# A change to a kernel

A Trainium2 kernel in Tile. Each change is traced through the code before it is run; then its result is given, and at the end why.

## The reference

~~~python
import math
import jax, jax.numpy as jnp
from jax import lax
import numpy as np
D_MODEL = 2048
BATCH = 1
SEQ = 512
DEPTH = 1
CHUNK = 64
N_META = 16
D_RWKV = 1024
RWKV_HEAD = 64
N_RWKV_HEADS = D_RWKV // RWKV_HEAD
D_DECAY_LORA = 64
D_AAA_LORA = 64
D_CONV = 1024
CONV_GROUP = 64
CONV_WIDTH = 3
RMS_EPS = 1e-6
LNX_EPS = 64e-5
RW_COLS = 4 * D_RWKV + D_DECAY_LORA + D_AAA_LORA
CV_COLS = 4 * D_CONV
IN_COLS = RW_COLS + CV_COLS
D_MIX = D_RWKV + D_CONV
kernel_name = "hymba_rwkv7_shortconv_block"
def _rmsnorm(x, g):
    xf = x.astype(jnp.float32)
    y = xf * lax.rsqrt(jnp.mean(xf * xf, axis=-1, keepdims=True) + RMS_EPS)
    return (y * g.astype(jnp.float32)).astype(x.dtype)
def _rwkv7_recurrence(r, decay, k, v, kk, b):
    bsz, L, H, N = r.shape
    xs = tuple(jnp.moveaxis(t.astype(jnp.float32), 1, 0) for t in (r, decay, k, v, kk, b))
    def step(S, inp):
        r_t, w_t, k_t, v_t, kk_t, b_t = inp
        sa = jnp.einsum('bhvk,bhk->bhv', S, kk_t)
        S = (S * w_t[:, :, None, :]
             - sa[..., None] * b_t[:, :, None, :]
             + v_t[..., None] * k_t[:, :, None, :])
        y_t = jnp.einsum('bhvk,bhk->bhv', S, r_t)
        return S, y_t
    S0 = jnp.zeros((bsz, H, N, N), jnp.float32)
    S, y_meta = lax.scan(step, S0, tuple(t[:N_META] for t in xs))
    real = tuple(t[N_META:].reshape((-1, CHUNK) + t.shape[1:]) for t in xs)
    def chunk_step(S, chunk):
        return lax.scan(step, S, chunk)
    S, y_real = lax.scan(chunk_step, S, real)
    y = jnp.concatenate([y_meta, y_real.reshape((-1,) + y_real.shape[2:])], axis=0)
    return jnp.moveaxis(y, 0, 1).astype(r.dtype)
def _causal_depthwise_conv(u, w):
    C = u.shape[-1]
    return lax.conv_general_dilated(
        u, w[:, None, :].astype(u.dtype),
        window_strides=(1,), padding=[(CONV_WIDTH - 1, 0)],
        dimension_numbers=('NWC', 'WIO', 'NWC'),
        feature_group_count=C)
def setup_inputs(seed: int = 0) -> dict:
    key = jax.random.key(seed)
    ks = jax.random.split(key, 20)
    f32 = jnp.float32
    x = jax.random.normal(ks[0], (BATCH, SEQ, D_MODEL), f32)
    meta_tokens = jax.random.normal(ks[1], (N_META, D_MODEL), f32)
    norm_in_g = 1.0 + 0.05 * jax.random.normal(ks[2], (DEPTH, D_MODEL), f32)
    w_in = jax.random.normal(ks[3], (DEPTH, D_MODEL, IN_COLS), f32) * D_MODEL ** -0.5
    mu_shift = jax.random.uniform(ks[4], (DEPTH, RW_COLS), f32)
    w0 = jax.random.uniform(ks[5], (DEPTH, D_RWKV), f32, minval=-6.0, maxval=1.0)
    w_lora_up = jax.random.normal(ks[6], (DEPTH, D_DECAY_LORA, D_RWKV), f32) * D_DECAY_LORA ** -0.5
    a0 = 0.1 * jax.random.normal(ks[7], (DEPTH, D_RWKV), f32)
    a_lora_up = jax.random.normal(ks[8], (DEPTH, D_AAA_LORA, D_RWKV), f32) * D_AAA_LORA ** -0.5
    k_k = 0.85 + 0.05 * jax.random.normal(ks[9], (DEPTH, D_RWKV), f32)
    k_a = 1.0 + 0.05 * jax.random.normal(ks[10], (DEPTH, D_RWKV), f32)
    r_k = 0.1 * jax.random.normal(ks[11], (DEPTH, N_RWKV_HEADS, RWKV_HEAD), f32)
    lnx_g = 1.0 + 0.05 * jax.random.normal(ks[12], (DEPTH, D_RWKV), f32)
    lnx_b = 0.01 * jax.random.normal(ks[13], (DEPTH, D_RWKV), f32)
    conv_w = jax.random.normal(ks[14], (DEPTH, CONV_WIDTH, D_CONV), f32) * CONV_WIDTH ** -0.5
    w_out = jax.random.normal(ks[15], (DEPTH, D_MIX, D_MODEL), f32) * D_MIX ** -0.5
    norm_f_g = 1.0 + 0.05 * jax.random.normal(ks[16], (D_MODEL,), f32)
    return {"x": x, "meta_tokens": meta_tokens, "norm_in_g": norm_in_g, "w_in": w_in,
            "mu_shift": mu_shift, "w0": w0, "w_lora_up": w_lora_up, "a0": a0,
            "a_lora_up": a_lora_up, "k_k": k_k, "k_a": k_a, "r_k": r_k,
            "lnx_g": lnx_g, "lnx_b": lnx_b, "conv_w": conv_w, "w_out": w_out,
            "norm_f_g": norm_f_g}
def reference(x, meta_tokens, norm_in_g, w_in, mu_shift, w0, w_lora_up, a0, a_lora_up,
              k_k, k_a, r_k, lnx_g, lnx_b, conv_w, w_out, norm_f_g):
    bsz = x.shape[0]
    meta = jnp.broadcast_to(meta_tokens[None].astype(x.dtype), (bsz, N_META, D_MODEL))
    h_res = jnp.concatenate([meta, x], axis=1)
    L = h_res.shape[1]
    H, N = N_RWKV_HEADS, RWKV_HEAD
    for l in range(DEPTH):
        hn = _rmsnorm(h_res, norm_in_g[l])
        P = hn @ w_in[l]
        Pr, Pc = P[..., :RW_COLS], P[..., RW_COLS:]
        prev = jnp.pad(Pr[:, :-1], ((0, 0), (1, 0), (0, 0)))
        Pr = Pr + (prev - Pr) * mu_shift[l]
        r = Pr[..., 0 * D_RWKV:1 * D_RWKV]
        k = Pr[..., 1 * D_RWKV:2 * D_RWKV]
        v = Pr[..., 2 * D_RWKV:3 * D_RWKV]
        g_r = Pr[..., 3 * D_RWKV:4 * D_RWKV]
        wl = Pr[..., 4 * D_RWKV:4 * D_RWKV + D_DECAY_LORA]
        al = Pr[..., 4 * D_RWKV + D_DECAY_LORA:]
        w_raw = -jax.nn.softplus(-(w0[l] + jnp.tanh(wl) @ w_lora_up[l])) - 0.5
        decay = jnp.exp(-jnp.exp(w_raw.astype(jnp.float32)))
        a = jax.nn.sigmoid(a0[l] + al @ a_lora_up[l])
        kk = (k * k_k[l]).reshape(bsz, L, H, N)
        kk = kk / jnp.maximum(jnp.linalg.norm(kk.astype(jnp.float32), axis=-1, keepdims=True), 1e-12).astype(kk.dtype)
        k = k * (1.0 + (a - 1.0) * k_a[l])
        rh = r.reshape(bsz, L, H, N)
        kh = k.reshape(bsz, L, H, N)
        vh = v.reshape(bsz, L, H, N)
        ah = a.reshape(bsz, L, H, N)
        y = _rwkv7_recurrence(rh, decay.reshape(bsz, L, H, N), kh, vh, kk, kk * ah)
        yf = y.astype(jnp.float32)
        mean = jnp.mean(yf, axis=-1, keepdims=True)
        var = jnp.mean(jnp.square(yf - mean), axis=-1, keepdims=True)
        yn = ((yf - mean) * lax.rsqrt(var + LNX_EPS)).reshape(bsz, L, D_RWKV)
        yn = (yn * lnx_g[l] + lnx_b[l]).astype(x.dtype)
        bonus = jnp.sum(rh * kh * r_k[l], axis=-1, keepdims=True) * vh
        y_a = (yn + bonus.reshape(bsz, L, D_RWKV)) * jax.nn.silu(g_r)
        Bg = Pc[..., 0 * D_CONV:1 * D_CONV]
        Cg = Pc[..., 1 * D_CONV:2 * D_CONV]
        hc = Pc[..., 2 * D_CONV:3 * D_CONV]
        g_c = Pc[..., 3 * D_CONV:4 * D_CONV]
        y_b = Bg * _causal_depthwise_conv(Cg * hc, conv_w[l]) * jax.nn.silu(g_c)
        mix = jnp.concatenate([y_a, y_b], axis=-1)
        h_res = h_res + mix @ w_out[l]
    out = _rmsnorm(h_res, norm_f_g)
    return out[:, N_META:]
_drawn_inputs = setup_inputs
def setup_inputs(seed=0):
    import zlib
    import numpy as np
    out = dict(_drawn_inputs(seed))
    spreads = {}
    factors = {'w_lora_up': 3.754,
     'a0': 5.063,
     'k_k': 12.272,
     'k_a': 3.761,
     'lnx_g': 3.981,
     'lnx_b': 28.445}
    for name, (base, spread) in spreads.items():
        noise = np.random.default_rng([zlib.crc32(name.encode()), seed]).standard_normal(out[name].shape)
        drawn = base * np.exp(spread * noise) if base else spread * noise
        out[name] = __import__('jax').numpy.asarray(drawn.astype(out[name].dtype))
    for name, factor in factors.items():
        out[name] = (out[name] * factor).astype(out[name].dtype)
    return out
~~~

## The kernel

This version passes the check below. Parts that the changes do not touch are left out, as marked.

~~~python
from contextlib import ExitStack, nullcontext
import numpy as np
import concourse.bass as bass
import concourse.tile as tile
from concourse import mybir
from concourse._compat import with_exitstack
F32 = mybir.dt.float32
F32R = mybir.dt.float32r
AF = mybir.ActivationFunctionType
ALU = mybir.AluOpType
AX = mybir.AxisListType
PSUM = bass.MemoryType.PSUM
# ... lines 13 to 34 left out
FW = dict(
    evac=34, start=1062, lora=2200, gram=8000, gram_b=13500, gram2=5500, misc=2000, v=2000, vt=1000, solve=39000, solve_first=42000,
    tr=3200, lev=3000, cp=4200, out=1500, begin=22800, p=2900, u=2900, s=4800, last=3700, mix=2600,
# ... lines 38 to 60 left out
def hymba_kernel(ctx: ExitStack, tc: tile.TileContext, xt, xtok, front, w_in, w_out, pv, lup, cst, gf, out):
# ... lines 62 to 91 left out
    def column(j):
        what = plan[j][0]
        return {"B": 0, "gc": 0, "C": 16}.get(what, 64 if what in ("k", "v", "lora") else 80)
# ... lines 95 to 121 left out
    cq = ph2.enter_context(tc.tile_pool(name="cq", bufs=1, side="right", reuse_waits="tile"))
# ... lines 123 to 159 left out
    def view(tag, n):
# ... lines 161 to 163 left out
        }.get(tag, [P, 2, NCH, P])
# ... lines 165 to 359 left out
    def use(what, i, ps):
# ... lines 361 to 367 left out
        elif what in ("r", "g"):
            t = cq.tile([P, SEQ], F32, tag=f"r{i % 2}" if what == "r" else "g", name=f"{what}{i}")
            shift_real(ps, tile_of[what] + i, f"{what}{i}", t, HEAD if (what, i) == ("r", 0) else TAIL)
            if what == "g":
                gate(t, f"r{i}")
                later(14000, lambda: nc.sync.dma_start(gated[i], t))
# ... lines 374 to 401 left out
        else:
# ... lines 403 to 407 left out
            o = direct.get(8 + i, cv)
            nc.vector.scalar_tensor_tensor(out=o, in0=cv, scalar=0.5, in1=g, op0=ALU.mult, op1=ALU.mult)
            if o is cv:
                later(9000, lambda: nc.sync.dma_start(mixd[8 + i], cv))
# ... lines 412 to 483 left out
    def later(ns, fn, due=False):
        pending.append((clock[0] + ns, fn, due))
        pending.sort(key=lambda e: e[0])
    def run_pending(upto, due=False):
        k = 0
        while k < len(pending) and pending[k][0] <= upto:
            if due and not pending[k][2]:
# ... lines 491 to 534 left out
        return t.rearrange("p (c s) -> p c s", s=CH)
    def lora_up(i):
        raw = cq.tile([P, 2, P], F32, tag="lur", name=f"lur{i}")
        hi = cq.tile([P, 2, P], F32R, tag="luh", name=f"luh{i}")
        lo = cq.tile([P, 2, P], F32R, tag="lul", name=f"lul{i}")
        nc.sync.dma_start(raw, lup[i])
        nc.scalar.copy(hi, raw)
        nc.vector.tensor_tensor(out=lo, in0=raw, in1=hi.bitcast(F32), op=ALU.subtract)
        return hi, lo
    def split(t, name, n):
        hi = tr(f"{name}_h", F32R)[:, 0:n]
        lo = tr(f"{name}_l", F32R)[:, 0:n]
        nc.scalar.copy(hi, t)
        nc.vector.tensor_tensor(out=lo, in0=t, in1=hi.bitcast(F32), op=ALU.subtract)
        return hi, lo
    heads = [(h, slice(64 * h, 64 * h + 64), slice(64 - 64 * h, 128 - 64 * h)) for h in range(2)]
    place = [(i % 2) * 4 + i // 2 for i in range(NPAIR)]
    dd = keep.tile([P, NCH, NPAIR], F32, name="dd")
    def spot(i, row, rows_n, c0, cn, step, o, n):
        d = opd[i]
        return bass.AP(
            tensor=d.tensor, offset=d.offset + (c0 * P + row) * OPW + o, ap=[[OPW, rows_n], [step * P * OPW, cn], [1, n]]
        )
    def stash(i, src, o, n, row=0, rows_n=P, c0=0, cn=NCH, step=1):
        nc.sync.dma_start(spot(i, row, rows_n, c0, cn, step, o, n), src)
    def behind(dst, src):
        with tc.issue_after(state["dma"]):
            nc.sync.dma_start(dst, src)
    def stash_later(ns, *a):
        later(ns, lambda: stash(*a))
    part_k, part_r, half_r = [cq.tile([P, 32], F32, name=n) for n in ("part_k", "part_r", "half_r")]
    for t in (part_k, part_r, half_r):
        nc.gpsimd.memset(t, 0.0)
    def block_sums(x, name, o):
        n = x.shape[1]
        t = tr(f"{name}_t")[:, 0:n]
        nc.vector.transpose(t, x)
        nc.vector.tensor_reduce(
            out=o[:, 0 : n // 32], in_=t.rearrange("p (b s) -> p b s", s=32), op=ALU.add, axis=AX.X
        )
        return o
    def prepare(i):
        p = i % 2
        until("k", i)
        k = got["k", i]
        ar = cq.tile([P, NCH, 2, CH], F32, tag="ar", name=f"ar{i}")
        bk = cq.tile([P, NCH, 3, CH], F32, tag="bk", name=f"bk{i}")
        e1 = cq.tile([P, NCH, CH + 1], F32, tag="e1", name=f"e1{i}")
        up = lora_up(i)
        fill(FW["start"] if i else 6700)
        tz = low_rank(i, 0, up, hv[:, 0, i : i + 1], f"tz{i}", -1.0)
        ta = low_rank(i, 1, up, hv[:, 1, i : i + 1], f"ta{i}", 0.0)
        nc.gpsimd.tensor_scalar(out=tz, in0=tz, scalar1=1.0, scalar2=None, op0=ALU.add)
        cc = tr(f"cc{i}")
        nc.vector.tensor_tensor_scan(cc, smask.rearrange("p c s -> p (c s)"), tz, 0.0, op0=ALU.mult, op1=ALU.add)
        nc.gpsimd.memset(e1[:, :, 0:1], 1.0)
        nc.scalar.activation(e1[:, :, 1 : CH + 1], c3(cc), AF.Exp, scale=ALPHA)
        e2 = tr(f"e2{i}")
        nc.scalar.activation(e2, cc, AF.Exp, scale=-ALPHA)
        te = tr(f"te{i}")
        nc.vector.scalar_tensor_tensor(out=te, in0=ta, scalar=1.0, in1=e2, op0=ALU.add, op1=ALU.mult)
        nc.vector.scalar_tensor_tensor(
            out=bk[:, :, 1], in0=c3(k), scalar=hv[:, 2, i : i + 1], in1=c3(te), op0=ALU.mult, op1=ALU.mult
        )
        nc.gpsimd.tensor_scalar(
            out=ta, in0=ta, scalar1=hv[:, 3, i : i + 1], scalar2=hv[:, 4, i : i + 1], op0=ALU.mult, op1=ALU.add
        )
        nc.vector.scalar_tensor_tensor(
            out=ar[:, :, 0], in0=c3(k), scalar=col(V_KK, i), in1=e1[:, :, 0:CH], op0=ALU.mult, op1=ALU.mult
        )
        nc.vector.tensor_tensor(out=ta, in0=ta, in1=k, op=ALU.mult)
        nc.vector.tensor_tensor(out=bk[:, :, 0], in0=c3(ta), in1=c3(e2), op=ALU.mult)
        nc.scalar.copy(bk[64:128, :, 2], bk[64:128, :, 0])
        nc.gpsimd.tensor_copy(dd[:, :, place[i]], e1[:, :, CH])
        nc.gpsimd.memset(ar[:, 0, 1], 0.0)
        until("r", i)
        r = got["r", i]
        nc.vector.tensor_tensor(
            out=ar[:, 1:NCH, 1], in0=c3(r), in1=e1[:, 1:NCH, 1 : CH + 1], op=ALU.mult
        )
# ... lines 615 to 621 stand in the diff
            for h, hs, ho in heads:
                nc.tensor.matmul(
                    z[h][:, c - c0],
                    bk[hs, c, h : h + 2, :].rearrange("p a s -> p (a s)"),
                    ar[hs, c].rearrange("p a s -> p (a s)"),
                    start=True, stop=True,
                )
        def masked(z, c0, c1):
            with ahead():
                for h in range(2):
                    state["masked"] = nc.vector.tensor_tensor(
                        out=gt[:, h, c0:c1],
                        in0=z[h],
                        in1=gmask[:, h].unsqueeze(1).to_broadcast([P, c1 - c0, P]),
                        op=ALU.mult,
                    ).ins
        za = [pz.tile([P, 4, P], F32, tag="tz", name=f"g{i}_0_{h}") for h in range(2)]
        zc = [pi.tile([P, 4, P], F32, tag=("misc", "ser")[h], name=f"g{i}_4_{h}") for h in range(2)]
        ze = [pm.tile([P, 1, P], F32, tag="main", name=f"g{i}_8_{h}") for h in range(2)]
        blocks = [(za, 0, 4), (zc, 4, 8), (ze, 8, 9)]
        if i == 2:
            blocks = blocks[2:] + blocks[:2]
        for z, a, b in blocks:
            for c in range(a, b):
                gram(z, c, a)
        for z, a, b in blocks:
            masked(z, a, b)
        sq = tr(f"sq{i}")
        nc.scalar.activation(sq, k, AF.Square, scale=col(V_KK, i))
        with tc.issue_after(state["masked"]):
            ns = block_sums(sq, f"sq{i}", part_k)
            nt = cq.tile([P, 32], F32, tag="nst", name=f"nst{i}")
            nc.vector.transpose(nt, ns)
            bs = block_sums(r, f"rk{i}", part_r)
            for a in (32, 96):
                nc.vector.tensor_copy(half_r[a - 32 : a], bs[a : a + 32])
            nc.vector.tensor_tensor(out=bs[0:96], in0=bs[0:96], in1=half_r[0:96], op=ALU.add)
            bt_ = cq.tile([P, 32], F32, tag="bst", name=f"bst{i}")
            nc.vector.transpose(bt_, bs)
# ... lines 661 to 667 stand in the diff
            run_pending(float("inf"))
        bt = cq.tile([P, NCH - 1, 2, CH // 2, 2], F32, tag="bt", name=f"bt{i}")
        nc.scalar.copy(bk[0:64, 0 : NCH - 1, 2], bk[64:128, 0 : NCH - 1, 1])
        nc.scalar.copy(bk[64:128, 0 : NCH - 1, 0], bk[0:64, 0 : NCH - 1, 1])
        for a in range(2):
            nc.vector.transpose(bt[:, :, :, :, a], bk[:, 0 : NCH - 1, 2 * a].rearrange("p c (t s) -> p c t s", t=2))
        sg = dp.tile([SCR], F32, tag="sg", name=f"sg{i}")
        sx = scr_x[i % 2]
        def rows(t, h):
            return bass.AP(tensor=t.tensor, offset=t.offset + h * 4 * NCH * BLK, ap=[[CH, CH], [4 * BLK, NCH], [1, CH]])
        for h in range(2):
            for u in range(2):
                o = 64 * h + 32 * u
                behind(
                    bass.AP(tensor=sg.tensor, offset=sg.offset + (18 * h + u) * 1024, ap=[[32, 32], [2048, NCH], [1, 32]]),
                    gt[o : o + 32, 1 - h, :, 32 * u : 32 * u + 32],
                )
        behind(sn.rearrange("(p s) -> p s", s=32), nt)
        NB = 8 * NCH
        d = cq.tile([NB, 256], F32, tag="d", name=f"d{i}").rearrange("p (s t) -> p s t", t=16)
        stash_later(1500, i, ar.rearrange("p c a s -> p c (a s)"), O_AR, 2 * CH)
        for h, hs, ho in heads:
            stash_later(9500 + 2500 * h, i, gt[:, h], O_G + P * h, P)
        nd2 = cq.tile([NB, 2, 16], F32, tag="nd2", name=f"nd2{i}")
        nd = cq.tile([NB, 16], F32, tag="nd", name=f"nd{i}")
        for u in range(2):
            behind(
                d[u : NB : 2],
                bass.AP(tensor=sg.tensor, offset=sg.offset + u * 528, ap=[[1024, 4 * NCH], [32, 16], [1, 16]]),
            )
        for h in range(2):
            behind(
                nd2[36 * h : 36 * h + 36],
                bass.AP(tensor=sn.tensor, offset=sn.offset + 2048 * (1 - h), ap=[[16, 36], [1024, 2], [1, 16]]),
            )
        y = cq.tile([NB, 256], F32, tag="y", name=f"y{i}").rearrange("p (s t) -> p s t", t=16)
        nc.gpsimd.memset(y, 0.0)
        with tc.issue_after(state["masked"]):
            nc.vector.tensor_tensor(out=nd, in0=nd2[:, 0], in1=nd2[:, 1], op=ALU.add)
        nc.vector.tensor_scalar(out=nd, in0=nd, scalar1=1e-24, scalar2=None, op0=ALU.max)
        nc.vector.reciprocal(nd, nd)
        yf = y.rearrange("p s t -> p (s t)")
        df = d.rearrange("p s t -> p (s t)")
        prod = tr(f"prod{i}")[0:NB, 0:512]
        tt = cq.tile([NB, 64], F32, tag="tt", name=f"tt{i}")
        nc.vector.tensor_copy(yf[:, 0:256:17], nd)
        nc.vector.tensor_tensor(out=tt[:, 0:8], in0=df[:, 1:256:34], in1=nd[:, 0:16:2], op=ALU.mult)
        nc.vector.tensor_tensor(out=yf[:, 1:256:34], in0=tt[:, 0:8], in1=nd[:, 1:16:2], op=ALU.mult)
        def sub(x, r0, c0, dims):
            return bass.AP(tensor=x.tensor, offset=x.offset + r0 * 16 + c0, ap=[list(x.ap[0])] + dims)
        for m in (2, 4, 8):
            n = 8 // m
            tq = tt[:, : n * m * m]
            size = dict(b=n, i=m, j=m, k=m)
            pq = prod[:, : n * m**3].rearrange("p (b i j k) -> p b i j k", **size)
            def multiply(x, y):
                if m == 2:
                    for a in range(2):
                        nc.vector.tensor_tensor(out=pq[:, :, a], in0=x(a), in1=y(a), op=ALU.mult)
                else:
                    for b in range(n):
                        nc.vector.tensor_tensor(out=pq[:, b], in0=x(b), in1=y(b), op=ALU.mult)
            def of(t, r0, c0, dims):
                if m == 2:
                    return lambda a: sub(t, r0, c0 + dims[0][0] * a, [[2 * m * 17, n]] + dims[1:])
                return lambda b: sub(t, r0 + 2 * m * b, c0 + 2 * m * b, dims)
            def inner(q):
                if m == 2:
                    return bass.AP(tensor=tq.tensor, offset=tq.offset, ap=[list(tq.ap[0]), [m * m, n], [1, m], [m, m]])
                return bass.AP(tensor=tq.tensor, offset=tq.offset + q * m * m, ap=[list(tq.ap[0]), [0, m], [1, m], [m, m]])
            multiply(of(d, 0, m, [[16, m], [0, m], [1, m]]), of(y, m, m, [[0, m], [1, m], [16, m]]))
            nc.vector.tensor_reduce(out=tq, in_=pq.rearrange("p b i j k -> p (b i j) k"), op=ALU.add, axis=AX.X)
            multiply(of(y, 0, 0, [[16, m], [0, m], [1, m]]), inner)
            nc.vector.tensor_reduce(out=sub(y, 0, m, [[2 * m * 17, n], [16, m], [1, m]]), in_=pq, op=ALU.add, axis=AX.X)
        xT = cq.tile([P, NCH, CH], F32, tag=f"xT{p}", name=f"xT{i}")
        xo = cq.tile([P, 4, CH], F32, tag=f"xo{p}", name=f"xo{i}")
        def load_inverse():
            for h in range(2):
                nc.sync.dma_start(xT[64 * h : 64 * h + 64], rows(sx, h))
                nc.sync.dma_start(
                    xo[64 - 64 * h : 128 - 64 * h],
                    bass.AP(
                        tensor=sx.tensor, offset=sx.offset + (4 + 4 * NCH * h) * BLK,
                        ap=[[CH, CH], [8 * BLK, 4], [1, CH]],
                    ),
                )
        corner = {}
        flat = [t.rearrange("p c s -> p (c s)") for t in (xT, xo)]
        def load_gram():
            for h in range(2):
                nc.sync.dma_start(
                    flat[0][64 * h : 64 * h + 64, 0:512],
                    bass.AP(tensor=sg.tensor, offset=sg.offset + (18 * h + 2) * 1024, ap=[[1024, 16], [0, 4], [1, 512]]),
                )
        def load_corner():
            for h in range(2):
                at, c = slice(64 * h, 64 * h + 64), 2 * (18 * h + 2)
                lower = y[c + 1 : c + 32 : 2].rearrange("p s t -> p (s t)")
                nc.sync.dma_start(
                    flat[1][at],
                    bass.AP(tensor=lower.tensor, offset=lower.offset, ap=[list(lower.ap[0]), [0, 4], [1, 256]]),
                )
                nc.sync.dma_start(flat[0][at, 512:576], y[c : c + 32 : 2].rearrange("p s t -> p (s t)"))
        def make_corner(r, second):
            if "w" not in corner:
                corner["w"] = tr(f"cornerw{i}")
            w = corner["w"]
            def of(t, o, dims):
                return bass.AP(tensor=t.tensor, offset=t.offset + o, ap=[list(t.ap[0])] + dims)
            right = of(flat[1], 0, [[0, 2], [16, 16], [1, 16]]) if second else of(flat[0], 16, [[0, 2], [32, 16], [1, 16]])
            left, to = (w, flat[0]) if second else (flat[0], w)
            with ahead():
                nc.vector.tensor_tensor(
                    out=of(w, 0, [[256, 2], [16, 16], [1, 16]]),
                    in0=of(left, r, [[16, 2], [1, 16], [0, 16]]), in1=right, op=ALU.mult,
                )
                nc.vector.tensor_reduce(
                    out=of(to, r, [[16, 2], [1, 16]]),
                    in_=of(w, 0, [[256, 2], [1, 16], [16, 16]]), op=ALU.add, axis=AX.X,
                )
        def store_corner():
            for h in range(2):
                nc.sync.dma_start(
                    bass.AP(
                        tensor=sx.tensor, offset=sx.offset + (36 * h + 4) * BLK + 16,
                        ap=[[2 * BLK, 16], [CH, 16], [1, 16]],
                    ),
                    flat[0][64 * h : 64 * h + 64, 512:576],
                )
        def store_blocks():
            nc.sync.dma_start(bass.AP(tensor=sx.tensor, offset=sx.offset, ap=[[BLK, 8 * NCH], [CH, 16], [1, 16]]), y)
# ... lines 799 to 806 stand in the diff
        later(begin + 2500, store_blocks, due=True)
        if p:
            corners(begin + 5000)
        else:
            state["corners"] = corners
        rest = p and i < NPAIR - 1
        for h, hs, ho in heads:
            for b in range(2):
                for t in range(2):
                    stash_later(
                        (28000 if rest else 18000 if p else 10000) + (1300 if p else 900) * (4 * h + 2 * b + t), i, bt[64 * h + 32 * b : 64 * h + 32 * b + 32, :, t].rearrange("p c s a -> p c (s a)"),
                        O_B + 64 * b, 64, 64 * h + 32 * t, 32, 0, NCH - 1,
                    )
        until("v", i)
        v = got["v", i]
        fill(FW["v"])
        vs = cq.tile([P, NCH, CH], F32, tag="vs", name=f"vs{i}")
        nc.vector.transpose(vs.rearrange("p c s -> p (c s)"), v)
        for b in range(4):
            for t in range(2):
                stash_later(
                    (38000 if rest else 26000 if p else 14000) + (1300 if p else 1000) * (2 * b + t), i, vs[32 * b : 32 * b + 32, :, 32 * t : 32 * t + 32],
                    O_UV + CH * (1 - b // 2) + 32 * (b % 2), 32,
                    64 * (1 - b // 2) + 32 * t, 32,
                )
        fill(FW["vt"])
        def load_bonus():
            for h, hs, ho in heads:
                nc.sync.dma_start(
                    r[hs], bass.AP(tensor=bn.tensor, offset=bn.offset + 2048 * (1 - h), ap=[[0, CH], [1, SEQ]])
                )
        later(3000, load_bonus)
        later(7500, lambda: nc.vector.tensor_tensor(out=r, in0=r, in1=v[:, CH:LP], op=ALU.mult))
        later(16500, lambda: nc.sync.dma_start(rbd[i], r))
        return dict(gt=gt, xT=xT, xo=xo, i=i)
    def invert(two):
        first = two[0]["i"]
        both = range(2)
        fill(FW["solve"] + 2400 * (first == 2) if first else FW["solve_first"] + 1100)
        run_pending(float("inf"), due=True)
        def wide(name):
            return tr(name)[:, 0 : 8 * CH].rearrange("p (q k s) -> p q k s", q=2, s=CH)
        quads = [(h, slice(64 * h, 64 * h + 32), slice(64 * h + 32, 64 * h + 64)) for h in range(2)]
        other = [slice(96, 128), slice(32, 64)]
        xn = [tr(f"xm{t['i']}") for t in two]
        with ahead():
            for q in both:
                state["turned"] = nc.vector.transpose(
                    xn[q][:, CH:LP], two[q]["xT"][:, 1:NCH].rearrange("p c s -> p (c s)")
                ).ins
        fill(FW["tr"])
        z = [pz.tile([P, 2, 4, 32], F32, tag="tz", name=f"t2{first}_{e}") for e in range(2)]
        for q in both:
            for k in range(4):
                for e, c in ((0, 2 * k + 2), (1, 2 * k + 1)):
                    for h, lo, hi in quads:
                        nc.tensor.matmul(
                            z[e][other[h] if e else hi, q, k], two[q]["gt"][lo, 1 - h, c, 32:CH],
                            xn[q][lo, c * CH : c * CH + 32], start=True, stop=True,
                        )
        ts_ = [wide(f"tm{first}_{e}") for e in range(2)]
        with ahead():
            for e in range(2):
                for h, lo, hi in quads:
                    nc.scalar.copy(ts_[e][hi, :, :, 0:32], z[e][hi])
        fill(FW["lev"])
        z = [pz.tile([P, 2, 4, 32], F32, tag="tz", name=f"z2{first}_{e}") for e in range(2)]
        for q in both:
            xT, xo = two[q]["xT"], two[q]["xo"]
            for k in range(4):
                for h, lo, hi in quads:
                    nc.tensor.matmul(
                        z[0][lo, q, k], ts_[0][hi, q, k, 0:32], xT[hi, 2 * k + 2, 32:CH], start=True, stop=True
                    )
                for h, lo, hi in quads:
                    nc.tensor.matmul(
                        z[1][lo, q, k], ts_[1][other[h], q, k, 0:32], xo[other[h], k, 32:CH], start=True, stop=True
                    )
        with ahead():
            for q in both:
# ... lines 887 to 894 left out
        later(5500, put_inverse)
        fill(FW["out"] if first < NPAIR - 2 else FW["begin"])
# ... lines 897 to 988 left out
    def norm(ch, z, ya, c):
# ... lines 990 to 1016 left out
        later(10500, put)
# ... lines 1018 to 1278 left out
    for u, unit in enumerate(units):
# ... lines 1280 to 1287 left out
        if g == 3:
            at(u + LATE.get(prod, 1), close, half, prod, z[prod])
# ... lines 1290 to 1420 left out
~~~

## The check

Each version is built for the chip and then run in the instruction-level simulator with its race detector on. The run must end, and the outputs must be finite and agree with the reference within bounds. A version can fail by a data race, a semaphore race, a deadlock, NaN or inf, wrong values, a read of memory that it has not written, or a refusal by the build. The simulator fills memory that was never written with NaN and refuses most reads of bytes that still belong to an earlier tile. Tile gives a tile its slot at its first write; tiles of one tag take their slots in the order in which the code first writes them, while other ready work may be reordered; a deadlock over slots is found when the kernel is built.

## Change 1, to the kernel above

~~~diff
--- before.py
+++ after.py
@@ -615,7 +615,7 @@
         nc.vector.scalar_tensor_tensor(
             out=r, in0=r, scalar=hv[:, 5, i : i + 1], in1=ta[:, CH:LP], op0=ALU.mult, op1=ALU.mult
         )
-        shift = {0: 2000, 1: 2500, 3: 6000}.get(i, 0)
+        shift = {0: 2000, 1: 2500, 3: 6000, 4: 1500, 6: 700}.get(i, 0)
         fill(FW["gram_b" if p else "gram"] + shift)
         gt = cq.tile([P, 2, NCH, P], F32, tag=f"gt{p}", name=f"gt{i}")
         def gram(z, c, c0):
@@ -661,7 +661,7 @@
         if p:
             state.pop("corners")(500)
         sn, bn = [dp.tile([P * 32], F32, tag=n, name=f"{n}{i}") for n in ("sn", "bn")]
-        later(9500, lambda: nc.sync.dma_start(bn.rearrange("(p s) -> p s", s=32), bt_))
+        later(11000, lambda: nc.sync.dma_start(bn.rearrange("(p s) -> p s", s=32), bt_))
         fill(FW["gram2"] - shift + 1700 * (i == 1) + 2000 * (i == 3))
         fill(FW["misc"])
         if not p:
@@ -799,8 +799,9 @@
         def corners(begin):
             for j in range(4):
                 later(begin + 2000 * j, lambda j=j: make_corner(512 + 32 * (j // 2), j % 2 == 1), due=True)
-            later(begin + 9000, store_corner, due=True)
-            later(begin + 9000 + 3000, load_inverse, due=True)
+            span = 12500 if i in (1, 3) else 9000
+            later(begin + span, store_corner, due=True)
+            later(begin + span + 3000, load_inverse, due=True)
         begin = 13000 if p else 13000
         later(9000 if p else 16000, load_gram, due=True)
         later(begin, load_corner, due=True)
~~~

### Trace

1. The diff, hunk by hunk.
   - `shift` gains `4: 1500, 6: 700`. It feeds `fill(FW["gram_b" if p else "gram"] + shift)` and, subtracted, `fill(FW["gram2"] - shift + ...)`.
   - The store of `bt_` (tag `bst`) into the DRAM tile `bn{i}` moves from `later(9500, ...)` to `later(11000, ...)`.
   - In `corners`, `store_corner` moves from `begin + 9000` to `begin + 12500` for i = 1 and 3, and `load_inverse` stays 3000 behind it. Buffers: `flat[0]`, `flat[1]`, `sx`, `xT`, `xo`.
   - No tag, shape, bank or explicit semaphore changes.

2. Shift for i = 4 and 6. The first fill becomes 9500 or 8700 and the second 5500 - 1500 = 4000 or 4800, both positive. These change only how much other work is emitted around the grams. Both pairs have p = 0, so `if not p: run_pending(float("inf"))` follows `fill(FW["misc"])` and emits every entry then pending, the `bn` store included.

3. Corners for i = 1. `corners(begin + 5000)` receives 13000 + 5000 = 18000. `make_corner` entries fall at 18000, 20000, 22000 and 24000, `store_corner` at 30500 and `load_inverse` at 33500; `store_blocks` is at 15500.
   - Could `load_inverse` overwrite `flat[0]` before `store_corner` reads it? `pending.sort(key=lambda e: e[0])` keeps 30500 before 33500.
   - Could the solve read `xT` before the load is emitted? `invert` calls `run_pending(float("inf"), due=True)` before its transpose of `xT`, and both entries carry `due=True`. Closed by that line; i = 3 has the same numbers.

4. The even pairs register corners by `state["corners"] = corners`, called with 500 in the next pair. The closure keeps its own even `i`, so its span is still 9000. Entries at 500 to 6500, 9500 and 12500 keep their order, and the due flush covers them also.

5. The `bn` store has a reader: `later(3000, load_bonus)` reads `bn.tensor` into `r[hs]`. Neither entry is due, so only time order decides which is emitted first in odd pairs. Tile derives dependences from emission order, so a reader emitted first has no edge from the later writer. Let T be the clock at the store's `later` call, and count the printed fills up to the `later(3000, load_bonus)` call.
   - i = 0, and every even pair: flushed by step 2's line before the load is registered.
   - i = 1: 5500 - 2500 + 1700 = 4700, then misc 2000, v 2000, vt 1000, giving 9700. The load is at T + 12700 and the store at T + 11000; order holds.
   - i = 3: 5500 - 6000 + 2000 = 1500, then 2000 + 2000 + 1000, giving 6500. The load is at T + 9500 and the store at T + 11000. The order turns.
   - i = 5 and 7: 5500 + 5000 = 10500. The load is at T + 13500; order holds.

6. Was i = 3 already turned before the change? Store and load were both at T + 9500. Python's sort is stable and the store was appended first, so the store came first. The old constant fits a passing kernel; the new one exceeds the tie by 1500.

7. Does anything else emit the store early at i = 3? `if not p` excludes it from the flush, and the store lacks `due`. The call `until("v", i)` stands between; its body and that of `fill` are left out, so whether they add 1500 or more to the clock cannot be told. On the printed fills the load is registered at T + 6500, when the store is still pending.

8. What would the early load touch? `bn3` is a new `dp` tile whose sole printed writer is the delayed store. The load would read it before its first write: unwritten DRAM. This is a read with no data of its own. The product `r * v` and `rbd[3]` would come from it.

9. Remaining place: `bt_` lives longer. Its next writer is the transpose in pair 4. That pair runs `fill(FW["start"])` and the gram fill of 9500 first, and Tile orders a slot reuse behind an emitted reader. No further fault is seen.

10. Weighing. The corner delay and the new shifts close on the sorted list and the due flush. The `bn` store against `load_bonus` at i = 3 does not: by the printed fills the load is emitted 1500 before its writer. The forecast is a read of never-written DRAM, with doubt left by the unseen clock cost of `until("v", 3)`, which could restore the order.

Verdict before the run: it reads memory that it has not written, or goes out of bounds (chance of passing: 42 in 100).

### Result

The version produced NaN or inf.

~~~text
NonfiniteError: bn3_3557 has 32768 nan elements, 100%
~~~

## Trying a fix

Steps 5 to 8 found this: `bn3` is loaded before its store is emitted. The 32768 elements, 100% NaN, match one `load_bonus` read of 64 by 512. The load must follow the 11000 store, so its own delay grows for `i == 3`, which keeps the change whole.

~~~diff
--- before.py
+++ after.py
@@ -837,5 +837,5 @@
                     r[hs], bass.AP(tensor=bn.tensor, offset=bn.offset + 2048 * (1 - h), ap=[[0, CH], [1, SEQ]])
                 )
-        later(3000, load_bonus)
+        later(5000 if i == 3 else 3000, load_bonus)
         later(7500, lambda: nc.vector.tensor_tensor(out=r, in0=r, in1=v[:, CH:LP], op=ALU.mult))
         later(16500, lambda: nc.sync.dma_start(rbd[i], r))
~~~

The load of pair 3 now falls at T + 11500 or later on the printed fills, behind the store at T + 11000, and its 5000 still precedes the product at 7500. Other pairs keep their order. No space or tag changes. The remaining risk is a second fault from the longer corner span or the new shifts, hidden by the NaN; both looked closed in the trace, so a pass is likely. Chance of passing: 84 in 100.

The patched version passed the check.

The pass confirms that `bn3` is now written before it is read, in the simulator; the patched version was not run on a chip. The patch cures the fault and keeps all three parts of the change. On the printed fills the margin in pair 3 is 500. It gives up 2000 of the emission lead of `load_bonus` over the product at 7500, which falls to 2500. The shifts and the corner span passed together, not each alone.

## Why change 1 failed

The deciding rule comes from the code: the pending list is emitted in time order, and a load emitted before its store gets no wait on it. Before the change, only a tie and the stable sort protected pair 3 on the printed fills, with no margin in them. A chip would be harmed: nothing makes the early load wait for the store, so `r` takes stale DRAM (not run).

The trace in hindsight. Steps 5 and 6 found that, on the printed fills, pair 3 alone turns the order, and the run bears them out.

Step 7 left open what `until("v", 3)` adds to the clock, its body being left out; the result shows that it did not restore the order. Step 8 expected unwritten bytes, and the message points to them. Steps 3 and 4, on the corner delays, hold: the patched version passed with them. Step 9 found no further fault in the longer life of `bt_`, and the patched version, which keeps the store at 11000, passed.

To carry over. When the delay of a deferred store changes, add up, for each loop index, what advances the clock between its registration and that of the deferred load of the same tile, and compare the two due times, exact ties and index-dependent terms included. Where a flush emits the store before the load is registered, as in the even pairs, the order already holds.
